# A change to a kernel

A Trainium2 kernel in Tile for eight cores. Each change is traced through the code before it is run; then its result is given, and at the end why.

## The inputs

From the reference program:

~~~python
D_MODEL = 1024
BATCH = 1
SEQ = 512
DEPTH = 2
HEAD_DIM = 64
A_Q_HEADS = 8
A_KV_HEADS = 2
A_GROUP = A_Q_HEADS // A_KV_HEADS
A_WINDOW = 128
A_BLOCK = 128
B_HEADS = 8
GRID_W = 64
NA_KH = 8
NA_KW = 16
RET_HEADS = 8
RET_DK = D_MODEL // RET_HEADS
RET_DV = 2 * D_MODEL // RET_HEADS
RET_CHUNK = 128
D_FF = 4 * D_MODEL
N_EVEN = (DEPTH + 1) // 2
N_ODD = DEPTH // 2
EVEN_SPLITS = (A_Q_HEADS * HEAD_DIM, A_KV_HEADS * HEAD_DIM, A_KV_HEADS * HEAD_DIM,
               B_HEADS * HEAD_DIM, B_HEADS * HEAD_DIM, B_HEADS * HEAD_DIM)
EVEN_IN = sum(EVEN_SPLITS)
EVEN_MIX = (A_Q_HEADS + B_HEADS) * HEAD_DIM
ODD_SPLITS = (RET_HEADS * RET_DK, RET_HEADS * RET_DK, RET_HEADS * RET_DV, RET_HEADS * RET_DV)
ODD_IN = sum(ODD_SPLITS)
ODD_MIX = RET_HEADS * RET_DV
RMS_EPS = 1e-6
GN_EPS = 1e-5
kernel_name = 'hybrid_swa_natten_retention_encoder'
_drawn_inputs = setup_float32
def setup_float32(seed: int = 0) -> dict:
    key = jax.random.key(0)
    ks = jax.random.split(key, 20)
    f32 = jnp.float32
    def nrm(k, shape, scale):
        return jax.random.normal(k, shape, f32) * scale
    def gain(k, shape):
        return 1.0 + 0.02 * jax.random.normal(k, shape, f32)
    hr = jnp.arange(RET_HEADS, dtype=f32)
    gamma = 1.0 - 2.0 ** (-5.0 - hr)
    base_logit = jnp.log(gamma) - jnp.log1p(-gamma)
    return {
        'x': nrm(ks[0], (BATCH, SEQ, D_MODEL), 1.0),
        'attn_norm_e': gain(ks[1], (N_EVEN, D_MODEL)),
        'w_in_e': nrm(ks[2], (N_EVEN, D_MODEL, EVEN_IN), D_MODEL ** -0.5),
        'q_norm_a': gain(ks[3], (N_EVEN, HEAD_DIM)),
        'k_norm_a': gain(ks[4], (N_EVEN, HEAD_DIM)),
        'sink_a': nrm(ks[5], (N_EVEN, A_Q_HEADS), 0.5),
        'q_norm_b': gain(ks[6], (N_EVEN, HEAD_DIM)),
        'k_norm_b': gain(ks[7], (N_EVEN, HEAD_DIM)),
        'rpb_b': nrm(ks[8], (N_EVEN, B_HEADS, 2 * NA_KH - 1, 2 * NA_KW - 1), 0.02),
        'w_out_e': nrm(ks[9], (N_EVEN, EVEN_MIX, D_MODEL), EVEN_MIX ** -0.5),
        'ret_norm_o': gain(ks[10], (N_ODD, D_MODEL)),
        'w_in_o': nrm(ks[11], (N_ODD, D_MODEL, ODD_IN), D_MODEL ** -0.5),
        'decay_fwd_o': base_logit[None] + nrm(ks[12], (N_ODD, RET_HEADS), 0.05),
        'decay_bwd_o': base_logit[None] + nrm(ks[13], (N_ODD, RET_HEADS), 0.05),
        'ret_gn_o': gain(ks[14], (N_ODD, ODD_MIX)),
        'w_out_o': nrm(ks[15], (N_ODD, ODD_MIX, D_MODEL), ODD_MIX ** -0.5),
        'mlp_norm': gain(ks[16], (DEPTH, D_MODEL)),
        'w_mlp_in': nrm(ks[17], (DEPTH, D_MODEL, D_FF), D_MODEL ** -0.5),
        'w_mlp_out': nrm(ks[18], (DEPTH, D_FF, D_MODEL), D_FF ** -0.5),
    }
def setup_float32(seed=0):
    import zlib
    import numpy as np
    out = dict(_drawn_inputs(seed))
    spreads = {}
    factors = {'attn_norm_e': 6.672,
     'q_norm_a': 8.0,
     'k_norm_a': 8.0,
     'sink_a': 8.0,
     'q_norm_b': 8.0,
     'k_norm_b': 8.0,
     'rpb_b': 8.0,
     'ret_norm_o': 3.334,
     'ret_gn_o': 22.415,
     'mlp_norm': 7.427}
    for name, (base, spread) in spreads.items():
        noise = np.random.default_rng([zlib.crc32(name.encode()), seed]).standard_normal(out[name].shape)
        drawn = base * np.exp(spread * noise) if base else spread * noise
        out[name] = __import__('jax').numpy.asarray(drawn.astype(out[name].dtype))
    for name, factor in factors.items():
        out[name] = (out[name] * factor).astype(out[name].dtype)
    return out
def setup_inputs():
    return {k: jnp.asarray(v).astype(jnp.bfloat16) for k, v in setup_float32(0).items()}
~~~

## The kernel

This version passes the check below.

~~~python
import math
import ml_dtypes
import numpy as np
import concourse.bass as bass
from concourse import mybir
BF = mybir.dt.bfloat16
FH = mybir.dt.float16
F32 = mybir.dt.float32
AF = mybir.ActivationFunctionType
OP = mybir.AluOpType
AX = mybir.AxisListType
GROUP = [list(range(8))]
NEG = -1e30
def input_shard_spec():
    c = ("core_a", "core_b", "hbm")
    return {
        "sink_a": (None, c),
        "rpb_b": (None, c, None, None),
        "decay_fwd_o": (None, c),
        "decay_bwd_o": (None, c),
        "ret_gn_o": (None, c),
        "w_mlp_in": (None, None, c),
        "w_mlp_out": (None, c, None),
        "w_out_o": (None, c, None),
    }
def _tables():
    p = np.arange(128)[:, None]
    rel = np.arange(384)[None, :] - 128 - p
    alibi = np.stack([np.where(np.abs(rel) <= 128, -(2.0 ** -(h + 1)) * np.abs(rel), NEG) for h in range(8)])
    cl = (127 - np.arange(128)) % 16
    masks = []
    for t, w0 in enumerate((0, 8, 24, 32)):
        c = 16 * t + cl
        cs = np.clip(c - 8, 0, 48)
        kc = w0 + np.arange(32)
        ok = (kc[None] >= cs[:, None]) & (kc[None] < cs[:, None] + 16)
        masks.append(np.broadcast_to(np.where(ok, 0.0, NEG)[:, None, :], (128, 8, 32)))
    masks = np.stack(masks, 1).reshape(128, 1024)
    return alibi.astype(ml_dtypes.bfloat16), masks.astype(ml_dtypes.bfloat16)
W0 = (0, 8, 24, 32)
WOFF = (16, 8, 8, 0)
def kernel(tc, ins, outs):
    nc = tc.nc
    alibi_np, masks_np = _tables()
    alibi_d = nc.inline_tensor(alibi_np, name="alibi_d")
    masks_d = nc.inline_tensor(masks_np, name="masks_d")
    rp_d = nc.dram_tensor("rp_scratch", [15, 16, 48], BF)
    x = ins["x"][0]
    out = outs[0][0]
    def after(dma, ins):
        info = mybir.DependencyInfo(mybir.DependencyClass.Sync, mybir.DependencyReason.DATA)
        tc.add_manual_dep(dma.ins, ins.ins.name, info, reason="pace the weight loads")
    sb = tc.sbuf_pool(name="sb", bufs=1)
    wk = tc.sbuf_pool(name="wk", bufs=2)
    pmm = tc.psum_pool(name="pmm", bufs=4)
    ptp = tc.psum_pool(name="ptp", bufs=2)
    pac = tc.psum_pool(name="pac", bufs=2)
    with sb as sb, wk as wk, pmm as pmm, ptp as ptp, pac as pac:
        T = lambda shape, dt, name: sb.tile(shape, dt, name=name)
        early_ctx = tc.sbuf_pool(name="early", bufs=1)
        early = early_ctx.__enter__()
        TE = lambda shape, dt, name: early.tile(shape, dt, name=name)
        mm = lambda: pmm.tile([128, 512], F32, name="mm")
        acc512 = lambda: pac.tile([128, 512], F32, name="ac")
        acc_tile = lambda: acc512()[:, 0:256].rearrange("p (k t) -> p k t", t=32)
        V, S, P, G = nc.vector, nc.scalar, nc.tensor, nc.gpsimd
        act = S.activation
        xs = TE([128, 4, 1024], BF, "xs")
        def load_x(n, eng):
            eng.dma_start(out=xs[:, n, :], in_=x[n * 128:(n + 1) * 128, :])
        load_x(0, nc.sync)
        load_x(2, nc.sync)
        load_x(3, nc.sync)
        gsA = T([8, 128], BF, "gsA")
        gsQ = T([2, 128], BF, "gsQ")
        gsB = T([26, 128], BF, "gsB")
        rps = T([15, 64], BF, "rps")
        scal = T([128, 3], BF, "scal")
        fold = lambda nm: ins[nm].rearrange("o (k p) -> (o k) p", p=128)
        V.memset(rps[:], 0.0)
        S.dma_start(out=gsA[:], in_=fold("attn_norm_e"))
        load_x(1, S)
        S.preload_act_table_set("natural_log_exp_and_others")
        sq128 = lambda dt, nm: T([128, 128], dt, nm)
        ident, flip, blk, o1024, o256, identh = (sq128(FH if nm == "identh" else BF, nm)[:] for nm in ("ident", "flip", "blk", "o1024", "o256", "identh"))
        idi = TE([128, 2, 128], F32, "idi")
        G.iota(idi[:, 0], [[1, 128]], base=0, channel_multiplier=-1, allow_small_or_imprecise_dtypes=True)
        G.iota(idi[:, 1], [[1, 128]], base=-127, channel_multiplier=1, allow_small_or_imprecise_dtypes=True)
        pid = nc.sync.partition_id()
        G.dma_start(out=rps[:, 16:47], in_=ins["rpb_b"][0, 0])
        for r0, a, b in ((0, "q_norm_a", "q_norm_b"), (1, "k_norm_a", "k_norm_b")):
            G.dma_start(out=gsQ[r0:r0 + 1, 0:64], in_=ins[a][:, :])
            G.dma_start(out=gsQ[r0:r0 + 1, 64:128], in_=ins[b][:, :])
        kA = TE([128, 512], FH, "kA")
        kB = TE([128, 512], FH, "kB")
        vA = TE([128, 4, 128], BF, "vA")
        vB = TE([128, 8, 128], BF, "vB")
        G.memset(kA[64:128, :], 0.0)
        G.memset(kB[0:64, :], 0.0)
        G.memset(vA[:, :, 64:128], 0.0)
        G.memset(vB[:, :, 0:64], 0.0)
        wrp = TE([128, 8, 48], BF, "wrp")
        base = rp_d[:, :, :]
        win = TE([128, 8, 384], BF, "win")
        w_in = ins["w_in_e"][0].rearrange("(k p) n -> p k n", p=128)
        kv = (pid >> 2) * 64
        def load_win(c):
            for i, off in list(enumerate((pid * 64, 768 + pid * 64, 512 + kv, 1280 + pid * 64, 640 + kv, 1792 + pid * 64)))[2 * c:2 * c + 2]:
                nc.sync.dma_start(out=win[:, :, i * 64:(i + 1) * 64], in_=w_in[:, :, bass.ds(off, 64)])
        load_win(0)
        rwin = bass.AP(rps[:].tensor, rps[:].offset, [rps[:].ap[0], [1, 16], [1, 48]])
        nc.sync.dma_start(out=rp_d[:, :, :], in_=rwin)
        load_win(1)
        load_win(2)
        ali = TE([128, 384], BF, "ali")
        nc.sync.dma_start(out=ali[:], in_=alibi_d[bass.ds(pid, 1), :, :].rearrange("o p n -> (o p) n"))
        nc.sync.dma_start(out=scal[:, 0:1], in_=ins["sink_a"][0:1, 0:1].partition_broadcast(128))
        msk = TE([128, 4, 8, 32], BF, "msk")
        nc.sync.dma_start(out=msk[:], in_=masks_d[:, :].rearrange("p (t r c) -> p t r c", t=4, r=8))
        src = bass.AP(base.tensor, 0, [[48, 128], [768, 8], [1, 48]])
        wrp_dma = nc.sync.dma_start(out=wrp[:], in_=src)
        xo = TE([64, 1024], BF, "xo")
        nc.sync.dma_start(out=xo[:], in_=x[bass.ds(pid * 64, 64), :])
        for i, nm in ((1, "decay_fwd_o"), (2, "decay_bwd_o")):
            nc.sync.dma_start(out=scal[:, i:i + 1], in_=ins[nm][0:1, 0:1].partition_broadcast(128))
        for r0, nr, nm in ((0, 8, "ret_norm_o"), (8, 16, "mlp_norm"), (24, 2, "ret_gn_o")):
            nc.sync.dma_start(out=gsB[r0:r0 + nr, :], in_=fold(nm))
        wo = T([128, 8, 1024], BF, "wo")
        w_oe = ins["w_out_e"][0].rearrange("(g r p) n -> g p r n", g=2, p=64)
        for g in range(2):
            dma = nc.sync.dma_start(out=wo[g * 64:(g + 1) * 64, :, :], in_=w_oe[g])
            after(dma, wrp_dma)
        w1, w2 = [None, None], [None, None]
        def load_mlp(l, w12):
            w1v = w12[:, 0:4, :].rearrange("p a (b n) -> p (a b) n", n=512)
            w2v = w12[:, 4:8, :]
            w1[l] = w1v
            w2[l] = w2v
            s1 = ins["w_mlp_in"][l].rearrange("(k p) n -> p k n", p=128)
            s2 = ins["w_mlp_out"][l].rearrange("(k p) n -> p k n", p=128)
            return [
                *(nc.sync.dma_start(out=w1v[:, 4 * i:4 * i + 4], in_=s1[:, 4 * i:4 * i + 4]) for i in range(2)),
                *(nc.sync.dma_start(out=w2v[:, 2 * i:2 * i + 2], in_=s2[:, 2 * i:2 * i + 2]) for i in range(2)),
            ]
        load_mlp(0, sb.tile([128, 8, 1024], BF, name="w12a", tag="w12a"))
        wio_b = T([128, 8, 768], BF, "wio")
        w_io = ins["w_in_o"][0].rearrange("(k p) n -> p k n", p=128)
        woo = T([128, 2, 1024], BF, "woo")
        def load_wio(c0, n, off):
            return nc.sync.dma_start(out=wio_b[:, :, c0:c0 + n], in_=w_io[:, :, bass.ds(off, n)])
        load_wio(0, 128, pid * 128)
        load_wio(128, 128, 1024 + pid * 128)
        load0 = [
            load_wio(256, 256, 2048 + pid * 256),
            load_wio(512, 256, 4096 + pid * 256),
            nc.sync.dma_start(out=woo[:], in_=ins["w_out_o"][0].rearrange("(c p) n -> p c n", p=128)),
        ]
        part = [T([128, 8, 8, 32], BF, f"part{h}") for h in range(2)]
        prec = [T([128, 8, 8, 32], BF, f"prec{h}") for h in range(2)]
        oa = [T([128, 8, 32], BF, f"oa{h}") for h in range(2)]
        orc = [T([128, 8, 32], BF, f"orc{h}") for h in range(2)]
        o2 = [T([128, 2, 256], BF, f"o2{h}") for h in range(2)]
        xg = [[T([128, 8, 32], FH if a == 1 else BF, f"xg{a}{h}") for h in range(2)] for a in range(2)]
        xga = [[T([128, 8, 8, 32], FH if a == 1 else BF, f"xga{a}{h}") for h in range(2)] for a in range(2)]
        fo = T([64, 1024], BF, "fo")
        class Ctx:
            pass
        C = Ctx()
        def open_cc(shared):
            C.ctx = tc.collective(replica_groups=GROUP, shared_outs=shared, sems=16)
            C.cc = C.ctx.__enter__()
            C.sems = list(C.cc.sems)
        def close_cc():
            C.ctx.__exit__(None, None, None)
        open_cc([s[:] for s in (*prec, *orc, *xga[0], *xga[1])])
        def a2a(dst, src, pat):
            s = C.sems.pop(0)
            inc = C.cc.remote_dma_broadcast_einops(dst, src, remote_sem=s, rearrange=pat)
            C.cc.wait_inc(s, inc, acquire=[dst])
        def gather(dst, src, pat):
            s = C.sems.pop(0)
            inc = C.cc.remote_dma_broadcast_einops(dst, src, remote_sem=s, repeat=pat)
            C.cc.wait_inc(s, inc, acquire=[dst])
        order_ctx = tc.manual_schedule(engines={mybir.EngineType.PE, mybir.EngineType.DVE, mybir.EngineType.Activation})
        order_ctx.__enter__()
        eps6 = T([128, 1], F32, "eps6")
        V.memset(eps6[:], 1e-6)
        V.tensor_scalar(ident, idi[:, 0], 0.0, None, op0=OP.is_equal)
        V.tensor_scalar(identh, idi[:, 0], 0.0, None, op0=OP.is_equal)
        V.tensor_scalar(flip, idi[:, 1], 0.0, None, op0=OP.is_equal)
        V.memset(o1024, 1.0 / 1024)
        V.memset(o256, 1.0 / 256)
        one = T([128, 128], BF, "one")[:]
        V.memset(one, 1.0)
        V.memset(blk, 0.0)
        for i in (0, 64):
            V.memset(blk[i:i + 64, i:i + 64], 1.0 / 64)
        eps5 = T([128, 1], F32, "eps5")
        V.memset(eps5[:], 1e-5)
        c80 = T([128, 1], F32, "c80")
        V.memset(c80[:], 80.0)
        lnk = T([128, 1], F32, "lnk")
        V.memset(lnk[:], -0.5 * math.log(128.0))
        gcA = T([128, 8], F32, "gcA")
        gcQ = T([128, 2], F32, "gcQ")
        gq = T([128, 1], F32, "gq")
        gk = gcQ[:, 1:2]
        gcol = T([128, 26], F32, "gcol")
        def gains(stage, n, dst, mul=1.0):
            gps = ptp.tile([128, 64], BF, name="tp")
            P.transpose(gps[:, 0:n], stage[:], ident[0:n, 0:n])
            V.tensor_scalar(dst[:], gps[:, 0:n], mul, None, op0=OP.mult)
        xT = TE([128, 8, 512], FH, "xT")
        ss = T([128, 4], F32, "ss")
        rs = T([128, 4], F32, "rs")
        E = T([128, 4], F32, "E")
        Eb = T([128, 4], BF, "Eb")
        El = T([128, 4], F32, "El")
        dE = TE([128, 2, 4, 128], BF, "dE")
        gA = gcA[:].unsqueeze(2).to_broadcast([128, 8, 128])
        def x_sq(n):
            junk = wk.tile([128, 1024], BF, name="junk", bufs=1)
            act(junk[:], xs[:, n, :], AF.Square, accum_out=ss[:, n:n + 1])
        def x_eps(hh):
            ns = slice(2 * hh, 2 * hh + 2)
            V.tensor_scalar(E[:, ns], ss[:, ns], 1e-6 / 1024 / 256, 1e-12 / 256, op0=OP.mult, op1=OP.add)
            V.tensor_copy(Eb[:, ns], E[:, ns])
            V.tensor_tensor(El[:, ns], E[:, ns], Eb[:, ns], OP.subtract)
            for n in (2 * hh, 2 * hh + 1):
                V.tensor_scalar(dE[:, 0, n, :], ident, E[:, n:n + 1], None, op0=OP.mult)
                V.tensor_scalar(dE[:, 1, n, :], ident, El[:, n:n + 1], None, op0=OP.mult)
        def e_bcast(ps, n, stop):
            for i in range(2):
                P.matmul(ps, one, dE[:, i, n, :], start=i == 0, stop=stop and i == 1, skip_group_check=True)
        qT = TE([128, 512], FH, "qT")
        vT = TE([128, 512], BF, "vT")
        hs = lambda hh: slice(256 * hh, 256 * hh + 256)
        pq = [[mm()[:, 0:256] for _ in range(2)] for _ in range(2)]
        sqs, rqs = {}, {}
        def MM(b, hh):
            for k in range(8):
                P.matmul(pq[b][hh], win[:, k, b * 128:(b + 1) * 128], xT[:, k, hs(hh)], start=k == 0, stop=k == 7, skip_group_check=True)
        def SQ(b, hh):
            sqs[b, hh] = wk.tile([128, 256], BF, name="qsq")
            act(sqs[b, hh][:], pq[b][hh], AF.Square)
        def SS(b, hh):
            ms = ptp.tile([128, 256], F32, name="tp")
            for c in range(2):
                e_bcast(ms[:, 128 * c:128 * c + 128], 2 * hh + c, False)
            P.matmul(ms[:], blk, sqs[b, hh][:], start=False, stop=True, skip_group_check=True)
            rqs[b, hh] = (wk.tile([128, 256], F32, name="rq", bufs=4), ms)
        def LE(b, hh):
            rq, ms = rqs[b, hh]
            act(rq[:], ms[:], AF.Ln)
            act(rq[:], rq[:], AF.Exp, scale=-0.5)
        def F(hh, dst, b, r0, r1, g):
            V.scalar_tensor_tensor(dst[r0:r1, hs(hh)], pq[b][hh][r0:r1, :], g[r0:r1, :], rqs[b, hh][0][r0:r1, :], OP.mult, OP.mult)
        FQ = lambda hh: F(hh, qT, 0, 0, 128, gq)
        FA = lambda hh: F(hh, kA, 1, 0, 64, gk)
        FB = lambda hh: F(hh, kB, 1, 64, 128, gk)
        vps = acc512()
        def warm(n, ps=None):
            ps = mm()[:, 0:128] if ps is None else ps[:, 0:128]
            for _ in range(n):
                P.matmul(ps, ident, flip, start=True, stop=True)
        sk, lam, l1 = (T([128, 2], F32, nm) for nm in ("sk", "lam", "l1"))
        nlb = T([128, 1], F32, "nlb")
        def decay1():
            V.tensor_copy(sk[:], scal[:, 1:3])
            V.scalar_tensor_tensor(l1[:], sk[:], -1.0, sk[:], OP.mult, OP.max)
            V.tensor_scalar(lam[:], sk[:], 0.0, None, op0=OP.min)
            act(l1[:], l1[:], AF.Exp, scale=-1.0)
            act(l1[:], l1[:], AF.Ln, bias=1.0)
        def decay2():
            V.tensor_tensor(lam[:], lam[:], l1[:], OP.subtract)
            V.tensor_scalar(nlb[:], lam[:, 1:2], -1.0, None, op0=OP.mult)
        def MV(hh, k0, k1):
            for k in range(k0, k1):
                P.matmul(vps[:, hs(hh)], win[:, k, 256:384], xT[:, k, hs(hh)], start=k == 0, stop=k == 7, skip_group_check=True)
        tps = {}
        def x_t(n):
            tp = tps[n] = ptp.tile([128, 8, 128], BF, name="tp")
            for k in range(8):
                P.transpose(tp[:, k, :], xs[:, n, k * 128:(k + 1) * 128], ident)
        def x_evac(n):
            xc = xT[:, :, n * 128:(n + 1) * 128]
            V.tensor_tensor(xc, tps[n][:], gA, OP.mult)
        rsb = TE([128, 512], F32, "rsb")
        def RSB():
            ps = acc512()
            for n in range(4):
                e_bcast(ps[:, 128 * n:128 * n + 128], n, True)
            act(rsb[:], ps[:], AF.Ln, scale=1e6)
            act(rsb[:], rsb[:], AF.Exp, scale=-0.5)
        x_t(0)
        gains(gsA, 8, gcA, 1.0 / 16)
        x_sq(0)
        x_sq(1)
        x_sq(2)
        x_sq(3)
        wps = acc512()
        warm(2, wps)
        x_evac(0)
        x_t(1)
        warm(2, wps)
        x_evac(1)
        x_t(2)
        warm(2, wps)
        x_eps(0)
        x_evac(2)
        x_t(3)
        warm(4, wps)
        x_evac(3)
        x_eps(1)
        MM(0, 0)
        SQ(0, 0)
        MM(0, 1)
        gains(gsQ, 2, gcQ)
        V.tensor_scalar(gq[:], gcQ[:, 0:1], 0.125, None, op0=OP.mult)
        SS(0, 0)
        LE(0, 0)
        SQ(0, 1)
        MM(1, 0)
        FQ(0)
        SS(0, 1)
        SQ(1, 0)
        LE(0, 1)
        MM(1, 1)
        SS(1, 0)
        FQ(1)
        LE(1, 0)
        SQ(1, 1)
        FA(0)
        SS(1, 1)
        LE(1, 1)
        RSB()
        qB = TE([128, 4, 8, 16], FH, "qB")
        G.tensor_copy(qB[:], qT[:].rearrange("p (r t c) -> p t r c", t=4, c=16))
        kBr = kB[:].rearrange("p (r c) -> p r c", c=64)
        acc = [acc_tile() for _ in range(2)]
        started = [False, False]
        tiles = []
        for n in range(4):
            lo, hi = max(0, n - 1), min(4, n + 2)
            N = (hi - lo) * 128
            c0 = (lo - (n - 1)) * 128
            tiles.append(dict(A=True, n=n, lo=lo, N=N, q=qT[:, n * 128:(n + 1) * 128], k=kA[:, lo * 128:hi * 128], bias=[(ident, ali[:, c0:c0 + N])]))
        for t in range(4):
            G.tensor_tensor(msk[:, t], wrp[:, :, WOFF[t]:WOFF[t] + 32], msk[:, t], OP.add)
            bias = [(flip, msk[:, t].rearrange("p r c -> p (r c)"))]
            tiles.append(dict(A=False, t=t, N=256, q=qB[:, t].rearrange("p r c -> p (r c)"), k=kBr[:, :, W0[t]:W0[t] + 32], bias=bias))
        def scores(d):
            N = d["N"]
            n1 = N + 1 if d["A"] else N
            sc = d["sc"] = mm()[:, 0:n1]
            P.matmul(sc[:, 0:N], d["q"], d["k"], start=True, stop=False, skip_group_check=True)
            for perm, b in d["bias"]:
                P.matmul(sc[:, 0:N], perm, b, start=False, stop=False, skip_group_check=True)
            if d["A"]:
                P.matmul(sc[:, N:n1], ident, scal[:, 0:1], start=False, stop=True, skip_group_check=True)
        def soft(d):
            n1 = d["sc"].shape[-1]
            negm = wk.tile([128, 1], F32, name="negm")
            V.tensor_reduce(negm[:], d["sc"], AX.X, OP.max, negate=True)
            d["p"] = wk.tile([128, 400], FH, name="p", bufs=3)
            d["sm"] = wk.tile([128, 1], F32, name="sm")
            act(d["p"][:, 0:n1], d["sc"], AF.Exp, bias=negm[:], accum_out=d["sm"][:])
        def norm_t(d):
            ri = wk.tile([128, 1], F32, name="ri")
            V.reciprocal(ri[:], d["sm"][:])
            dg = wk.tile([128, 128], FH, name="dg")
            V.tensor_scalar(dg[:], identh, ri[:], None, op0=OP.mult)
            J = d["N"] // 128
            tp = d["tp"] = ptp.tile([128, 3, 128], F32, name="tp")
            for j in range(J):
                P.matmul(tp[:, j, :], d["p"][:, j * 128:(j + 1) * 128], dg[:], start=True, stop=True)
        def evac(d, i):
            J = d["N"] // 128
            tp = d["tp"]
            d["pT"] = wk.tile([128, 3, 128], FH, name="pT", bufs=3)
            act(d["pT"][:, 0:J, :], tp[:, 0:J, :], AF.Copy)
        def pv1(h, lhsT, rhs, outap):
            P.matmul(outap, lhsT, rhs, start=not started[h], stop=False, skip_group_check=True)
            started[h] = True
        def pv(d):
            pT = d["pT"]
            if d["A"]:
                n = d["n"]
                for j in range(d["N"] // 128):
                    for h in range(2):
                        pv1(h, vA[:, d["lo"] + j, :], pT[:, j, :].rearrange("p (r c) -> p r c", c=64)[:, :, h * 32:(h + 1) * 32], acc[h][:, 2 * n:2 * n + 2, :])
            else:
                t = d["t"]
                h = t // 2
                for j in range(2):
                    pv1(h, vB[:, t * 2 + j, :], pT[:, j, :], acc[h][:, :, 16 * (t % 2):16 * (t % 2) + 16])
                if t % 2 == 1:
                    V.tensor_copy(oa[h][:], acc[h][:])
                    a2a(orc[h][:], oa[h][:], "R p S f -> S p R f")
        vW = TE([128, 4, 8, 32], BF, "vW")
        di = T([128, 25, 32], F32, "di")
        def extra(i):
            if i == -2:
                MV(0, 0, 8)
            elif i == -1:
                MV(1, 0, 8)
            elif i == 0:
                V.tensor_tensor(vT[:], vps[:], rsb[:], OP.mult)
                vTr = vT[:].rearrange("p (r c) -> p r c", c=64)
                for t in range(4):
                    G.tensor_copy(vW[:, t], vTr[:, :, W0[t]:W0[t] + 32])
                for a in range(4):
                    G.iota(di[a * 32:(a + 1) * 32], [[32, 25], [1, 32]], base=-(64 * a + 288), channel_multiplier=-1, allow_small_or_imprecise_dtypes=True)
                tp = pmm.tile([128, 8, 128], BF, name="vtp", tag="mm")
                for n in range(4):
                    P.transpose(tp[:, n, :], vT[:, n * 128:(n + 1) * 128], ident)
                V.tensor_copy(vA[:, :, 0:64], tp[:, 0:4, 0:64])
            elif i == 2:
                tp = tpv[0] = pmm.tile([128, 8, 128], BF, name="vtp", tag="mm")
                for t in range(4):
                    for hf in range(2):
                        P.transpose(tp[:, t * 2 + hf, :], vW[:, t, 4 * hf:4 * hf + 4, :].rearrange("p r c -> p (r c)"), ident)
            elif i == 3:
                V.tensor_copy(vB[:, :, 64:128], tpv[0][:, :, 64:128])
            elif i == 6:
                gains(gsB, 26, gcol)
                xrp = ptp.tile([128, 8, 64], BF, name="tp")
                for k in range(8):
                    P.transpose(xrp[:, k, :], xo[:, k * 128:(k + 1) * 128], ident[0:64, 0:64])
                act(xr0[:], xrp[:], AF.Copy)
        tpv = [None]
        xr0 = T([128, 8, 64], BF, "xr0")
        for i in range(-3, 10):
            if i == -3:
                scores(tiles[0])
                FA(1)
                continue
            if i + 3 < 8:
                scores(tiles[i + 3])
            if 0 <= i + 1 < 8:
                soft(tiles[i + 1])
            if i == -1:
                FB(1)
            extra(i)
            if i == -1:
                FB(0)
            if 0 <= i < 8:
                norm_t(tiles[i])
            if 0 <= i - 1 < 8:
                evac(tiles[i - 1], i - 1)
            if 0 <= i - 2 < 8:
                pv(tiles[i - 2])
            if i == 5:
                decay1()
        dmat = T([128, 25, 32], BF, "dmat")
        fl = lambda t: t[:].rearrange("p w c -> p (w c)")
        e1 = xs[:].rearrange("p n d -> p (n d)").bitcast(F32)[:, 0:800]
        decay2()
        V.tensor_scalar(e1, fl(di), nlb[:], None, op0=OP.mult)
        V.scalar_tensor_tensor(fl(di), fl(di), lam[:, 0:1], e1, OP.mult, OP.min)
        act(fl(dmat), fl(di), AF.Exp, bias=lnk[:])
        warm(10)
        early_ctx.__exit__(None, None, None)
        late_ctx = tc.sbuf_pool(name="late", bufs=1, reuse_waits="tile")
        late = late_ctx.__enter__()
        w12l = late.tile([128, 8, 1024], BF, name="w12l")
        load1 = load_mlp(1, w12l)
        prec2 = [late.tile([128, 8, 8, 32], BF, name=f"prec2{h}") for h in range(2)]
        xga2 = [late.tile([128, 8, 8, 32], BF, name=f"xga2{h}") for h in range(2)]
        def gb(c0, n=8):
            return gcol[:, c0:c0 + n].unsqueeze(2).to_broadcast([128, n, 32])
        def sqmm(sq):
            ms = ptp.tile([128, 32], F32, name="tp")
            for k in range(8):
                P.matmul(ms[:], o1024, sq[:, k, :], start=k == 0, stop=k == 7)
            ln = wk.tile([128, 32], F32, name="ln")
            act(ln[:], ms[:], AF.Ln, bias=eps6[:])
            return ln
        def rb(r, n=8):
            return r[:].unsqueeze(1).to_broadcast([128, n, 32])
        def r2_of(sq, nm):
            ln = sqmm(sq)
            r2 = T([128, 32], F32, nm)
            act(r2[:], ln[:], AF.Exp, scale=-1.0)
            return r2
        def square(src):
            sq = wk.tile([128, 8, 32], BF, name="osq")
            act(sq[:], src, AF.Square)
            return sq
        marks = {}
        def mlp_in(l, h, X, f, hb):
            ps = mm()[:, 0:256]
            for k in range(8):
                marks[l, h, f] = P.matmul(ps, w1[l][:, k, f * 128:(f + 1) * 128], X[:, :, k, :], start=k == 0, stop=k == 7)
            r = wk.tile([128, 256], F32, name="relu")
            act(r[:], ps, AF.Relu)
            V.tensor_tensor(hb[:, f, :], r[:], r[:], OP.mult)
        def put(h, m, ps, on_act=None):
            dst = part[h][:, :, m, :]
            src = ps.rearrange("p (s t) -> p s t", t=32)
            if m % 2 if on_act is None else on_act:
                act(dst, src, AF.Copy)
            else:
                V.tensor_copy(dst, src)
        def mlp_out(l, h, hb, m):
            ps = mm()[:, 0:256]
            for f in range(4):
                P.matmul(ps, w2[l][:, f, m * 128:(m + 1) * 128], hb[:, f, :], start=f == 0, stop=f == 3)
            put(h, m, ps)
        A2 = "R p S m t -> S p R m t"
        def send(h, m0, m1, pr):
            a2a(pr[h][:, :, m0:m1, :], part[h][:, :, m0:m1, :], A2)
        def part_sum(pr, m0, m1, ps, first=True):
            for r in range(8):
                P.matmul(ps[:, m0:m1, :].rearrange("p k t -> p (k t)"), ident, pr[:, r, m0:m1, :].rearrange("p k t -> p (k t)"), start=first and r == 0, stop=r == 7, skip_group_check=True)
        x1, r2a, x1sq = [None, None], [None, None], [None, None]
        for h in range(2):
            ps = acc_tile()
            P.matmul(ps[:], ident, xr0[:, :, h * 32:(h + 1) * 32], start=True, stop=False, skip_group_check=True)
            for m in range(8):
                for r in range(8):
                    P.matmul(ps[:, m, :], wo[:, r, m * 128:(m + 1) * 128], orc[h][:, r, :], start=False, stop=r == 7, skip_group_check=True)
            V.tensor_tensor(xg[0][h][:], ps, gb(8), OP.mult)
            gather(xga[0][h][:], xg[0][h][:], "R p k t -> S p R k t")
            x1[h] = T([128, 8, 32], F32, f"x1_{h}")
            sq = square(ps[:])
            act(x1[h][:], ps[:], AF.Copy)
            x1sq[h] = sq
        warm(8)
        x2 = [None, None]
        x2sq = [None, None]
        x2s = [None, None]
        def res_mlp(h, xin, r2, pr, nm, sqr):
            xo_ = T([128, 8, 32], F32, nm)
            t1 = wk.tile([128, 8, 32], F32, name="t1")
            sq = wk.tile([128, 8, 32], BF, name="osq")
            pss = [acc_tile() for _ in range(2)]
            for j in range(2):
                part_sum(pr[h], 4 * j, 4 * j + 4, pss[j])
            for j in range(2):
                js = slice(4 * j, 4 * j + 4)
                V.tensor_tensor(t1[:, js], pss[j][:, js], rb(r2, 4), OP.mult)
                V.tensor_tensor(xo_[:, js], t1[:, js], xin[:, js], OP.add)
                act(sq[:, js], xo_[:, js], AF.Square)
            return xo_, sq
        def odd_x2(h):
            x2[h], x2sq[h] = res_mlp(h, x1[h], r2a[h], prec, f"x2_{h}", True)
        def odd_send(h):
            ln = sqmm(x2sq[h])
            r1 = wk.tile([128, 32], F32, name="r1")
            act(r1[:], ln[:], AF.Exp, scale=-0.5)
            t2 = wk.tile([128, 8, 32], F32, name="t2")
            V.tensor_tensor(t2[:], x2[h][:], gb(0), OP.mult)
            V.tensor_tensor(xg[1][h][:], t2[:], rb(r1), OP.mult)
            xhi, xlo = (T([128, 8, 32], BF, f"x{nm}{h}") for nm in ("hi", "lo"))
            G.tensor_copy(xhi[:], x2[h][:])
            G.tensor_tensor(xlo[:], x2[h][:], xhi[:], OP.subtract)
            x2s[h] = (xhi, xlo)
            gather(xga[1][h][:], xg[1][h][:], "R p k t -> S p R k t")
        qo = T([128, 2, 256], BF, "qo")
        ko = T([128, 4, 128], BF, "ko")
        vo = T([128, 4, 256], BF, "vo")
        sg = T([128, 2, 2, 256], BF, "sg")
        Xc = [None, None]
        def odd_copy(h):
            Xc[h] = wk.tile([128, 8, 8, 32], FH, name="Xc", bufs=1)
            for j in range(2):
                rs_ = slice(4 * j, 4 * j + 4)
                V.tensor_copy(Xc[h][:, :, rs_], xga[1][h][:, rs_].rearrange("p r k t -> p k r t"))
        def odd_qk(h, bs=(0, 1)):
            X = xga[1][h]
            for b in bs:
                ps = mm()[:, 0:256]
                for k in range(8):
                    P.matmul(ps, wio_b[:, k, b * 128:(b + 1) * 128], X[:, :, k, :], start=k == 0, stop=k == 7)
                dst = qo[:, h, :] if b == 0 else ko[:, 2 * h:2 * h + 2, :].rearrange("p a t -> p (a t)")
                if (h, b) == (1, 1):
                    V.tensor_copy(dst, ps)
                else:
                    act(dst, ps, AF.Copy)
        def odd_v(h, js=(0, 1)):
            for j in js:
                ps = mm()[:, 0:256]
                for k in range(8):
                    P.matmul(ps, Xc[h][:, k, 4 * j:4 * j + 4, :].rearrange("p r t -> p (r t)"), wio_b[:, k, 256:512], start=k == 0, stop=k == 7)
                vj = wk.tile([128, 256], BF, name="vj")
                nm = wk.tile([128, 1], F32, name="nm")
                act(vj[:], ps, AF.Copy, scale=-1.0 / 256, accum_out=nm[:])
                V.tensor_scalar(vo[:, 2 * h + j, :], ps, nm[:], None, op0=OP.add)
        gps, sig = {}, {}
        def odd_g(h, bs):
            X = xga[1][h]
            if 0 in bs:
                gps[h] = mm()[:].rearrange("p (b t) -> p b t", b=2)
            for b in bs:
                for k in range(8):
                    P.matmul(gps[h][:, b, :], wio_b[:, k, 512 + b * 128:640 + b * 128], X[:, :, k, :], start=k == 0, stop=k == 7, skip_group_check=True)
        def silu(h, bs=slice(0, 2), steps=range(4)):
            if h not in sig:
                sig[h] = wk.tile([128, 2, 256], F32, name="sige")
            e = sig[h][:, bs]
            for s in steps:
                if s == 0:
                    act(e, gps[h][:, bs], AF.Relu, bias=c80[:])
                elif s == 1:
                    act(e, e, AF.Exp, scale=-1.0, bias=c80[:])
                elif s == 2:
                    act(e, e, AF.Ln, bias=1.0)
                else:
                    act(e, e, AF.Exp, scale=-1.0)
        def silu_gate(h, bs=(0, 1)):
            e = sig[h]
            for b in bs:
                V.scalar_tensor_tensor(sg[:, b, h, :], gps[h][:, b, :], gcol[:, 24 + b:25 + b], e[:, b, :], OP.mult, OP.mult)
        hbs = {}
        def hb_tile(l, h):
            hbs[l, h] = wk.tile([128, 4, 256], BF, name="hb")
            return hbs[l, h]
        hb = hb_tile(0, 0)
        for f in range(4):
            mlp_in(0, 0, xga[0][0], f, hb)
        for m in range(8):
            mlp_out(0, 0, hb, m)
            if m == 0:
                r2a[0] = r2_of(x1sq[0], "r2_00")
            if m == 1:
                r2a[1] = r2_of(x1sq[1], "r2_01")
            if m % 4 == 3:
                send(0, m - 3, m + 1, prec)
        hb = hb_tile(0, 1)
        for f in range(4):
            mlp_in(0, 1, xga[0][1], f, hb)
            if f == 2:
                odd_x2(0)
        for m in range(8):
            mlp_out(0, 1, hb, m)
            if m == 1:
                odd_send(0)
            if m % 4 == 3:
                send(1, m - 3, m + 1, prec)
        aTs = [wk.tile([128, 4, 256], BF, name="aT") for _ in range(2)]
        def ret_scores(h, kts):
            aT = aTs[h]
            for kt in kts:
                ps = mm()[:, 0:256]
                P.matmul(ps, ko[:, kt, :], qo[:, h, :], start=True, stop=True)
                w0 = h - kt // 2 - 8 * (kt % 2) + 9
                V.tensor_tensor(aT[:, kt, :].rearrange("p (r c) -> p r c", c=32), ps.rearrange("p (r c) -> p r c", c=32), dmat[:, w0:w0 + 15:2, :], OP.mult)
        odd_qk(0)
        odd_copy(0)
        odd_x2(1)
        odd_v(0, (0,))
        odd_send(1)
        odd_v(0, (1,))
        odd_g(0, (0, 1))
        ret_scores(0, (0, 1))
        silu(0)
        odd_copy(1)
        odd_qk(1, (1,))
        odd_v(1, (0,))
        ret_scores(0, (2, 3))
        silu_gate(0)
        odd_v(1, (1,))
        odd_qk(1, (0,))
        fr = sb.tile([64, 8, 1024], BF, name="fr", tag="w12a")
        close_cc()
        open_cc([*(s[:] for s in (*prec2, *prec, *xga2)), fr[:]])
        ysg, ysq, yps = {}, {}, {}
        def ret_pv(h):
            ps = mm()[:].rearrange("p (b t) -> p b t", b=2)
            for b in range(2):
                for kt in range(4):
                    P.matmul(ps[:, b, :], vo[:, kt, b * 128:(b + 1) * 128], aTs[h][:, kt, :], start=kt == 0, stop=kt == 3, skip_group_check=True)
            ysq[h] = wk.tile([128, 2, 256], BF, name="ysq")
            act(ysq[h][:], ps, AF.Square)
            yps[h] = ps
            if h == 0:
                ret_gate(h)
        def ret_gate(h):
            ysg[h] = wk.tile([128, 2, 256], BF, name="ysg")
            V.tensor_tensor(ysg[h][:], yps[h], sg[:, :, h, :], OP.mult)
        def ret_norm(h, then=None):
            ms = ptp.tile([128, 256], F32, name="tp")
            for b in range(2):
                P.matmul(ms[:], o256, ysq[h][:, b, :], start=b == 0, stop=b == 1)
            rt = wk.tile([128, 256], F32, name="rt")
            act(rt[:], ms[:], AF.Ln, bias=eps5[:])
            act(rt[:], rt[:], AF.Exp, scale=-0.5)
            if then:
                then()
            for b in range(2):
                V.tensor_tensor(o2[h][:, b, :], ysg[h][:, b, :], rt[:], OP.mult)
        def odd_out(h, also=None):
            for m in range(8):
                ps = mm()[:, 0:256]
                for b in range(2):
                    P.matmul(ps, woo[:, b, m * 128:(m + 1) * 128], o2[h][:, b, :], start=b == 0, stop=b == 1)
                put(h, m, ps, m % 2 == 1 if h else m % 4 == 3)
                if also:
                    also(m)
                if m % 4 == 3:
                    send(h, m - 3, m + 1, prec2)
        x3, r2b, x3sq = [None, None], [None, None], [None, None]
        x3ps = {}
        def odd_x3(h, *pieces):
            pss = x3ps.setdefault(h, {})
            for j in pieces:
                pss[j] = acc_tile()
                js = slice(4 * j, 4 * j + 4)
                for i, part2 in enumerate(x2s[h]):
                    P.matmul(pss[j][:, js].rearrange("p k t -> p (k t)"), ident, part2[:, js].rearrange("p k t -> p (k t)"), start=i == 0, stop=False, skip_group_check=True)
                part_sum(prec2[h], 4 * j, 4 * j + 4, pss[j], False)
                V.tensor_tensor(xg[0][h][:, js], pss[j][:, js], gb(16 + 4 * j, 4), OP.mult)
                gather(xga2[h][:, :, js], xg[0][h][:, js], "R p k t -> S p R k t")
        def x3_save(h):
            pss = x3ps[h]
            x3[h] = T([128, 8, 32], F32, f"x3_{h}")
            x3sq[h] = wk.tile([128, 8, 32], BF, name="osq")
            for j in range(2):
                js = slice(4 * j, 4 * j + 4)
                act(x3sq[h][:, js], pss[j][:, js], AF.Square)
                V.tensor_copy(x3[h][:, js], pss[j][:, js])
        def also(m):
            if m % 2 == 0:
                silu(1, steps=(m // 2,))
            if m == 3:
                ret_scores(1, (2, 3))
        ret_pv(0)
        ret_scores(1, (0, 1))
        ret_norm(0)
        odd_g(1, (0, 1))
        odd_out(0, also)
        ret_pv(1)
        silu_gate(1)
        odd_x3(0, 0)
        ret_gate(1)
        ret_norm(1, lambda: odd_x3(0, 1))
        x3_save(0)
        odd_out(1)
        def finish_sum(h, m0, m1):
            ps = acc_tile() if m0 < 6 else mm()[:, 0:256].rearrange("p (k t) -> p k t", t=32)
            part_sum(prec[h], m0, m1, ps)
            return ps
        def finish(h, m0, m1, ps):
            n = m1 - m0
            t1 = wk.tile([128, 6, 32], F32, name="t1f")
            V.tensor_tensor(t1[:, 0:n], ps[:, m0:m1], rb(r2b[h], n), OP.mult)
            xb = wk.tile([128, 6, 32], BF, name="xb")
            V.tensor_tensor(xb[:, 0:n], t1[:, 0:n], x3[h][:, m0:m1], OP.add)
            return xb
        def finish_t(h, m0, m1, xb):
            ho = slice(32 * h, 32 * h + 32)
            n = m1 - m0
            cs = slice(128 * m0, 128 * m1)
            tp = ptp.tile([32, 6, 128], BF, name="tp")
            for k in range(n):
                P.transpose(tp[:, k, :], xb[:, k, :], ident)
            V.tensor_copy(fo[ho, cs], tp[:, 0:n].rearrange("p k f -> p (k f)"))
            gather(fr[ho, :, cs], fo[ho, cs], "R p f -> S p R f")
            nc.sync.dma_start(out=out.rearrange("(r h p) d -> h p r d", h=2, p=32)[h][:, :, cs], in_=fr[ho, :, cs])
        hb = hb_tile(1, 0)
        for f in range(4):
            mlp_in(1, 0, xga2[0], f, hb)
            if f == 3:
                odd_x3(1, 0, 1)
                x3_save(1)
        for m in range(8):
            mlp_out(1, 0, hb, m)
            if m == 1:
                r2b[0] = r2_of(x3sq[0], "r2_10")
            if m == 5:
                r2b[1] = r2_of(x3sq[1], "r2_11")
            if m % 4 == 3:
                send(0, m - 3, m + 1, prec)
        hb = hb_tile(1, 1)
        for f in range(4):
            mlp_in(1, 1, xga2[1], f, hb)
            if f == 1:
                ps0 = finish_sum(0, 0, 4)
            if f == 2:
                ps1 = finish_sum(0, 4, 8)
                xb0 = finish(0, 0, 4, ps0)
            if f == 3:
                xb1 = finish(0, 4, 8, ps1)
                finish_t(0, 0, 4, xb0)
        for m in range(8):
            mlp_out(1, 1, hb, m)
            if m == 1:
                finish_t(0, 4, 8, xb1)
            if m in (5, 7):
                send(1, {5: 0, 7: 6}[m], m + 1, prec)
        ps0 = finish_sum(1, 0, 6)
        ps1 = finish_sum(1, 6, 8)
        finish_t(1, 0, 6, finish(1, 0, 6, ps0))
        finish_t(1, 6, 8, finish(1, 6, 8, ps1))
        close_cc()
        order_ctx.__exit__(None, None, None)
        late_ctx.__exit__(None, None, None)
        for dma, at in zip((*load0, *load1), ((0, 0, 0), (0, 0, 1), (0, 0, 2), (0, 1, 0), (0, 1, 1), (0, 1, 2), (0, 1, 3))):
            after(dma, marks[at])
~~~

## The check

Each version is built for the chip and then run in the instruction-level simulator with its race detector on. The run must end, and the outputs must be finite and agree with the reference within bounds. A version can fail by a data race, a semaphore race, a deadlock, NaN or inf, wrong values, a read of memory that it has not written, or a refusal by the build. The simulator fills memory that was never written with NaN and refuses most reads of bytes that still belong to an earlier tile. Tile gives a tile its slot at its first write; tiles of one tag take their slots in the order in which the code first writes them, while other ready work may be reordered; a deadlock over slots is found when the kernel is built. The race detector takes semaphore waits and drains, with what follows from them, as order. Queue order serves between TensorE's matmuls and transposes, except in the row-tile case below; on another engine it does not order a compute instruction's write after an earlier compute instruction's read, whatever the distance. It also counts as data races, when nothing orders them, two engines on one PSUM bank and 32-partition quadrant, reads included; two matmuls from different row tiles of one tiling mode into one bank and quadrant; and two Pool instructions in which different Q7 cores both read or both write the same 16 partitions, the cores being counted from each operand's start partition. A wait on an engine's compute instruction covers its earlier compute instructions. Most reads of SBUF or PSUM bytes last written under another tensor's name are refused, padding included.

## Change 1, to the kernel above

~~~diff
--- before.py
+++ after.py
@@ -305,37 +305,30 @@
         warm(2, wps)
         x_evac(1)
         x_t(2)
-        warm(2, wps)
+        x_evac(2)
+        MM(0, 0)
+        x_t(3)
+        x_evac(3)
+        SQ(0, 0)
+        MM(1, 0)
         x_eps(0)
-        x_evac(2)
-        x_t(3)
-        warm(4, wps)
-        x_evac(3)
+        SQ(1, 0)
+        SS(0, 0)
+        LE(0, 0)
+        MM(0, 1)
         x_eps(1)
-        MM(0, 0)
-        SQ(0, 0)
-        MM(0, 1)
+        SS(1, 0)
         gains(gsQ, 2, gcQ)
         V.tensor_scalar(gq[:], gcQ[:, 0:1], 0.125, None, op0=OP.mult)
-        SS(0, 0)
-        LE(0, 0)
+        FQ(0)
+        LE(1, 0)
         SQ(0, 1)
-        MM(1, 0)
-        FQ(0)
+        FA(0)
+        MM(1, 1)
         SS(0, 1)
-        SQ(1, 0)
+        SQ(1, 1)
         LE(0, 1)
-        MM(1, 1)
-        SS(1, 0)
-        FQ(1)
-        LE(1, 0)
-        SQ(1, 1)
-        FA(0)
-        SS(1, 1)
-        LE(1, 1)
-        RSB()
         qB = TE([128, 4, 8, 16], FH, "qB")
-        G.tensor_copy(qB[:], qT[:].rearrange("p (r t c) -> p t r c", t=4, c=16))
         kBr = kB[:].rearrange("p (r c) -> p r c", c=64)
         acc = [acc_tile() for _ in range(2)]
         started = [False, False]
@@ -374,10 +367,10 @@
             tp = d["tp"] = ptp.tile([128, 3, 128], F32, name="tp")
             for j in range(J):
                 P.matmul(tp[:, j, :], d["p"][:, j * 128:(j + 1) * 128], dg[:], start=True, stop=True)
-        def evac(d, i):
+        def evac(d):
             J = d["N"] // 128
             tp = d["tp"]
-            d["pT"] = wk.tile([128, 3, 128], FH, name="pT", bufs=3)
+            d["pT"] = wk.tile([128, 3, 128], FH, name="pT", bufs=5)
             act(d["pT"][:, 0:J, :], tp[:, 0:J, :], AF.Copy)
         def pv1(h, lhsT, rhs, outap):
             P.matmul(outap, lhsT, rhs, start=not started[h], stop=False, skip_group_check=True)
@@ -399,59 +392,92 @@
                     a2a(orc[h][:], oa[h][:], "R p S f -> S p R f")
         vW = TE([128, 4, 8, 32], BF, "vW")
         di = T([128, 25, 32], F32, "di")
-        def extra(i):
-            if i == -2:
-                MV(0, 0, 8)
-            elif i == -1:
-                MV(1, 0, 8)
-            elif i == 0:
-                V.tensor_tensor(vT[:], vps[:], rsb[:], OP.mult)
-                vTr = vT[:].rearrange("p (r c) -> p r c", c=64)
-                for t in range(4):
-                    G.tensor_copy(vW[:, t], vTr[:, :, W0[t]:W0[t] + 32])
-                for a in range(4):
-                    G.iota(di[a * 32:(a + 1) * 32], [[32, 25], [1, 32]], base=-(64 * a + 288), channel_multiplier=-1, allow_small_or_imprecise_dtypes=True)
-                tp = pmm.tile([128, 8, 128], BF, name="vtp", tag="mm")
-                for n in range(4):
-                    P.transpose(tp[:, n, :], vT[:, n * 128:(n + 1) * 128], ident)
-                V.tensor_copy(vA[:, :, 0:64], tp[:, 0:4, 0:64])
-            elif i == 2:
-                tp = tpv[0] = pmm.tile([128, 8, 128], BF, name="vtp", tag="mm")
-                for t in range(4):
-                    for hf in range(2):
-                        P.transpose(tp[:, t * 2 + hf, :], vW[:, t, 4 * hf:4 * hf + 4, :].rearrange("p r c -> p (r c)"), ident)
-            elif i == 3:
-                V.tensor_copy(vB[:, :, 64:128], tpv[0][:, :, 64:128])
-            elif i == 6:
-                gains(gsB, 26, gcol)
-                xrp = ptp.tile([128, 8, 64], BF, name="tp")
-                for k in range(8):
-                    P.transpose(xrp[:, k, :], xo[:, k * 128:(k + 1) * 128], ident[0:64, 0:64])
-                act(xr0[:], xrp[:], AF.Copy)
-        tpv = [None]
+        di = T([128, 25, 32], F32, "di")
         xr0 = T([128, 8, 64], BF, "xr0")
-        for i in range(-3, 10):
-            if i == -3:
-                scores(tiles[0])
-                FA(1)
-                continue
-            if i + 3 < 8:
-                scores(tiles[i + 3])
-            if 0 <= i + 1 < 8:
-                soft(tiles[i + 1])
-            if i == -1:
-                FB(1)
-            extra(i)
-            if i == -1:
-                FB(0)
-            if 0 <= i < 8:
-                norm_t(tiles[i])
-            if 0 <= i - 1 < 8:
-                evac(tiles[i - 1], i - 1)
-            if 0 <= i - 2 < 8:
-                pv(tiles[i - 2])
-            if i == 5:
-                decay1()
+        vt = {}
+        def v_evac():
+            V.tensor_tensor(vT[:], vps[:], rsb[:], OP.mult)
+            vTr = vT[:].rearrange("p (r c) -> p r c", c=64)
+            for t in range(4):
+                G.tensor_copy(vW[:, t], vTr[:, :, W0[t]:W0[t] + 32])
+            for a in range(4):
+                G.iota(di[a * 32:(a + 1) * 32], [[32, 25], [1, 32]], base=-(64 * a + 288), channel_multiplier=-1, allow_small_or_imprecise_dtypes=True)
+        def vA_t():
+            tp = pmm.tile([128, 8, 128], BF, name="vtp", tag="mm")
+            for n in range(4):
+                P.transpose(tp[:, n, :], vT[:, n * 128:(n + 1) * 128], ident)
+            V.tensor_copy(vA[:, :, 0:64], tp[:, 0:4, 0:64])
+        def vB_t():
+            tp = vt[1] = pmm.tile([128, 8, 128], BF, name="vtp", tag="mm")
+            for t in range(4):
+                for hf in range(2):
+                    P.transpose(tp[:, t * 2 + hf, :], vW[:, t, 4 * hf:4 * hf + 4, :].rearrange("p r c -> p (r c)"), ident)
+        def vB_evac():
+            V.tensor_copy(vB[:, :, 64:128], vt[1][:, :, 64:128])
+        def residual():
+            gains(gsB, 26, gcol)
+            xrp = ptp.tile([128, 8, 64], BF, name="tp")
+            for k in range(8):
+                P.transpose(xrp[:, k, :], xo[:, k * 128:(k + 1) * 128], ident[0:64, 0:64])
+            act(xr0[:], xrp[:], AF.Copy)
+        s_, f_, n_, e_, p_ = (lambda i, g=g: g(tiles[i]) for g in (scores, soft, norm_t, evac, pv))
+        s_(0)
+        MV(0, 0, 8)
+        SS(1, 1)
+        f_(0)
+        FQ(1)
+        G.tensor_copy(qB[:], qT[:].rearrange("p (r t c) -> p t r c", t=4, c=16))
+        LE(1, 1)
+        FA(1)
+        s_(1)
+        RSB()
+        FB(0)
+        FB(1)
+        f_(1)
+        s_(2)
+        MV(1, 0, 4)
+        n_(0)
+        f_(2)
+        s_(3)
+        MV(1, 4, 8)
+        e_(0)
+        n_(1)
+        v_evac()
+        f_(3)
+        s_(4)
+        e_(1)
+        n_(2)
+        vA_t()
+        f_(4)
+        s_(5)
+        e_(2)
+        n_(3)
+        p_(0)
+        f_(5)
+        s_(6)
+        e_(3)
+        n_(4)
+        vB_t()
+        p_(1)
+        f_(6)
+        vB_evac()
+        s_(7)
+        e_(4)
+        n_(5)
+        p_(2)
+        f_(7)
+        e_(5)
+        n_(6)
+        p_(3)
+        p_(4)
+        residual()
+        e_(6)
+        p_(5)
+        n_(7)
+        decay1()
+        e_(7)
+        p_(6)
+        p_(7)
         dmat = T([128, 25, 32], BF, "dmat")
         fl = lambda t: t[:].rearrange("p w c -> p (w c)")
         e1 = xs[:].rearrange("p n d -> p (n d)").bitcast(F32)[:, 0:800]
~~~

### Trace

1. Hunks in the diff's order.
 - Prologue: two `warm` calls go; `MM(0,0)` moves ahead of `x_t(3)`. The `MM`, `SQ`, `SS`, `LE` and `F` calls interleave anew (tags mm, tp, qsq, rq). `SS(1,1)`, `LE(1,1)`, `FQ(1)`, `RSB()` and the Pool copy into `qB` move later.
 - `evac` loses an argument; pT goes from 3 to 5 buffers.
 - `extra` and the loop become named functions and one flat list. `di = T([128, 25, 32], F32, "di")` now stands twice. `MV(1)` is split in two. Tags mm, tp, ac, p, sm and pT are touched.

2. Early reads. `MM(0,0)` reads `xT[:, k, 0:256]`, written by `x_evac(0)` and `x_evac(1)`, both before it. `MM(0,1)` reads columns 256:512; `x_evac(2)` and `x_evac(3)` precede it. `SS(0,0)` and `SS(1,0)` read `dE` for n = 0,1 after `x_eps(0)`. `SS(0,1)` reads n = 2,3 after `x_eps(1)`. `x_eps(1)` reads `ss[:, 2:4]`, filled by `x_sq(2)` and `x_sq(3)` far above. All are traced write before read.

3. Does tag tp (2 slots) close a cycle on the fixed queues? First writes: x_t(0), gains A, x_t(1), x_t(2), x_t(3), SS(0,0), SS(1,0), gains Q, SS(0,1), SS(1,1). Each x_t has the previous `x_evac` before it. Gains Q is the third live tile and needs `LE(0,0)`. ACT reaches that after SQ(0,0) and SQ(1,0), which need only MM(0,0) and MM(1,0), earlier on PE. SS(0,1) takes a slot freed by the gains copy or LE(1,0). SS(1,1) takes the other, since LE(0,1) follows SS(0,1). No release sits behind its waiter.

4. Tag qsq (2 slots): SQ(0,0), SQ(1,0), then SQ(0,1) needs SS(0,0), already on PE; SQ(1,1) needs SS(1,0), also earlier. Tag rq has 4 buffers and 4 tiles, written in the order (0,0), (1,0), (0,1), (1,1). No cycle.

5. Tag mm (4 slots). First writes: pq00, pq10, pq01, pq11, sc0. sc0 needs pq00 free; its last reader `FQ(0)` precedes `s_(0)`, and waits on `LE(0,0)` and `gq`, both above. sc1 takes pq01's slot after `FQ(1)`, or sc0's after `f_(0)`. `FB(0)` and `FB(1)`, the last readers of pq10 and pq11, come before `s_(2)`. Middle: at `s_(4)`, `f_(3)` has been issued; the vA tile is emptied at once. At `vB_t`, only sc6 and vtp are live. Last: `s_(7)` comes after `f_(6)` and `vB_evac`. At most two live after `FB(1)`.

6. Are the operands of the first scores ready? `s_(0)` reads `qT[:, 0:128]` and `kA[:, 0:256]`, which `FQ(0)` and `FA(0)` cover. `s_(1)` reads `kA[:, 0:384]`, needing `FA(1)`, issued just before. `FA(1)` needs `LE(1,1)`; ACT runs LE(0,1), the exp of `f_(0)`, then LE(1,1). That exp needs sc0 and negm0, and LE(1,1) needs `SS(1,1)`, all ahead of `s_(1)` on PE. `s_(4)` needs `qB`, whose Pool copy follows `FQ(1)` in the trace, and kB from both FBs. The Pool mask additions take their data only from DMAs, so they cannot close a loop.

7. Tag ac (2 slots): wps, vps, the RSB tile, acc[0], acc[1]. wps finishes with its last `warm`, so RSB has a bank while vps is live. `p_(0)` first-writes both acc tiles; by then the `Ln` of `RSB` and `v_evac` stand earlier on ACT and DVE. The passing order had RSB before vps; the swap needs no third bank.

8. Does splitting `MV(1)` damage accumulation? Its k = 0 matmul has `start=True`, which clears the bits of the vps bank. The Trainium skill's PSUM page says bits go, not data; columns 0:256 are complete, with no later matmul onto them. Between k = 3 and k = 4 come `n_(0)` and `s_(3)`, in tp and mm banks, so the bits for columns 256:512 stay set. Sums are right.

9. Softmax tags. sm has 2 buffers, released by the reciprocal in `norm_t`: f_(2) follows n_(0), f_(3) follows n_(1), f_(7) follows n_(5). p has 3 buffers, released by n, looser still. tp: n_(1) follows e_(0), n_(2) follows e_(1), n_(6) follows e_(5). At `residual()`, tp6 is live; gains takes the other slot, its DVE copy frees it, xrp takes it, its ACT copy frees it, and n_(7) follows. ACT then runs e_(6), which needs only n_(6). pT peaks at three live, under 5.

10. Are V data written before the PV matmuls? `v_evac` follows both MV halves and `RSB`. `vA_t` precedes `p_(0)`. `vB_t` reads the Pool-written `vW`; `vB_evac` precedes `p_(4)`. The order p_(0) to p_(7) is kept, so `started` works: acc[0] and acc[1] each get one `start=True`, and later fresh columns find a clear bit and overwrite. `oa[0]` is copied after tile 5, `oa[1]` after tile 7. Cross-engine PSUM use (SQ on ACT and F on DVE on one bank) is tracked within the tile.

11. The doubled `di`. Both have tag "di" with one buffer. The first handle is never written, so by slot-at-first-write it never holds the slot. The iotas in `v_evac`, the two DVE ops and the final Exp all name the second, since the closure resolves `di` when called. No stale name is read. Any builder objection to an untouched tile is not visible in these lines.

12. Space. pT grows by 2 x 768 = 1536 bytes. Summed roughly, sb is about 114304, early 43520 and wk 47712, so about 205536 bytes of about 212800. Even a counted second `di` of 3200 bytes stays under.

13. Names. The generator of lambdas binds `g=g`, and `evac(d)` now takes one argument, matching. `gcol`, `xr0` and `vt` exist before use. `decay1` precedes `decay2`; `e1` over `xs` comes after all readers of `xs`.

14. Weighing: no cycle, unwritten read or unordered pair emerges. The riskiest access is the score tile of `s_(0)` taking pq00's bank, closed by `FQ(0)` before it in code order. The untouched first `di` leaves small doubt. The forecast is a pass.

Verdict before the run: it passes the check (chance of passing: 88 in 100).

### Result

The version passed the check.

## Why change 1 passed

A near version read memory that it had not written, or went out of bounds:

~~~text
concourse.bass_interp.WorkerFailure: Worker process crashed during simulation: 1 (exit code 1), 2 (exit code 1), 3 (exit code 1), 4 (exit code 1), 5 (exit code 1), 6 (exit code 1), 7 (exit code 1), 8 (exit code 1)
Worker 1 raised RuntimeError: Attempt to read data for sbuf tensor qT_239 (id: 66) accessed memory that's partially uninitialized
(The other workers' errors are in this exception's `raised`, and on stderr.)
~~~

From that version to this one:

~~~diff
--- before.py
+++ after.py
@@ -330,5 +330,4 @@
         LE(0, 1)
         qB = TE([128, 4, 8, 16], FH, "qB")
-        G.tensor_copy(qB[:], qT[:].rearrange("p (r t c) -> p t r c", t=4, c=16))
         kBr = kB[:].rearrange("p (r c) -> p r c", c=64)
         acc = [acc_tile() for _ in range(2)]
@@ -428,6 +427,7 @@
         f_(0)
         FQ(1)
+        G.tensor_copy(qB[:], qT[:].rearrange("p (r t c) -> p t r c", t=4, c=16))
+        LE(1, 1)
         FA(1)
-        LE(1, 1)
         s_(1)
         RSB()
~~~

The easiest break was a consumer running ahead of its half-width producer, because the change moves `FQ(1)` and `LE(1, 1)` behind `s_(0)`. `FQ(0)` writes only `qT[:, 0:256]` and `FQ(1)` writes `qT[:, 256:512]`, while the Pool copy into `qB` reads all of `qT`. Here `G.tensor_copy(qB[:], ...)` stands after both `FQ(0)` and `FQ(1)`, so every byte has a writer.

The near version kept that copy in the prologue, before `FQ(1)`. Its message, a read of `qT_239` that is "partially uninitialized", fits exactly: one half was written and the other was not. Tile orders a read only behind writes already traced, so a later write cannot rescue it. That rule follows from Tile's dependency tracking in code order and from the message.

The same diff also moves `LE(1, 1)` ahead of `FA(1)`. `FA(1)` reads `rqs[1, 1]`, whose rq tile only `LE(1, 1)` writes. In the near version that read was unwritten too, but the message names only qT; the failure at rq is not run.

The other risks close as well. `FQ(0)` precedes `s_(0)` on the mm tag, and the start of `MV(1, 0, 4)` clears bits but not the finished columns 0:256.

On a chip. No chip run of this version is shown, and a pass in the simulator leaves that open.

The trace in hindsight. The forecast was right. Step 6 decided it: it placed the Pool copy after `FQ(1)` and `LE(1, 1)` before `FA(1)`. It did not spell out that the copy reads both halves of `qT`, which is what the near version broke.

Step 6 is false in two phrases. "All ahead of `s_(1)` on PE" holds for sc0 and `SS(1,1)` but not for negm0, which a `V.tensor_reduce` writes on DVE; the order still closes, because that reduction stands before `FQ(1)` there and needs only sc0. The other phrase is "which `FQ(0)` and `FA(0)` cover", said of `qT[:, 0:128]` and `kA[:, 0:256]`. `FA(0)` writes kA rows 0 to 63 only; rows 64 to 127 come from `G.memset(kA[64:128, :], 0.0)`.

The pass settles the doubts of steps 11 and 12: the builder accepts the doubled `di`, and the space suffices. No step rested on left-out lines.

To carry over. When a reordering separates the writers of two halves of a tile, check that each full-width reader, on Pool too, stands in code order after both halves, and that each scale tile is written before the operation that uses it.
